# A change to a kernel

A Trainium2 kernel in raw Bass. Each change is traced through the code before it is run; then its result is given, and at the end why.

## The inputs

From the reference program:

~~~python
D_MODEL = 1024
BATCH = 1
SEQ = 256
DEPTH = 2
N_MIXERS = 4
D_FF = 2816
EPS = 1e-6
S5_GROUP = 16
S5_GROUPS = D_MODEL // S5_GROUP
S5_STATE = 64
DT_MIN = 1e-3
DT_MAX = 1e-1
CONV_W = 31
GM_CHUNK = 128
GM_E = 2 * D_MODEL
GM_HEADS = 8
HEAD_DIM = 64
AT_HEADS = D_MODEL // HEAD_DIM
PATTERNS = ((128, 1), (512, 4), (2048, 16))
N_PATTERNS = len(PATTERNS)
BLOCK = 128
NUM_BUCKETS = 32
MAX_DISTANCE = 2048
N_A_LAYERS = DEPTH // 2
N_B_LAYERS = DEPTH - N_A_LAYERS
ALPHA = (2.0 * DEPTH) ** 0.25
BETA = (8.0 * DEPTH) ** -0.25
LN_EPS = 1e-5
NEG_INF = -1e30
RET_HEADS = 4
RET_QK_DIM = D_MODEL // RET_HEADS
RET_V_DIM = 2 * D_MODEL // RET_HEADS
RET_CHUNK = 128
RET_IN = 2 * RET_HEADS * RET_QK_DIM + 2 * RET_HEADS * RET_V_DIM
NSA_HEADS = 16
NSA_GROUPS = 4
NSA_REP = NSA_HEADS // NSA_GROUPS
NSA_HEAD_DIM = D_MODEL // NSA_HEADS
N_BRANCH = 3
CMP_STRIDE = 16
CMP_LEN = 2 * CMP_STRIDE
CMP_HIDDEN = 256
SLC_BLOCK = 64
SLC_TOPK = 16
WINDOW = 512
Q_BLOCK = 128
PEER_HEADS = 8
def setup_inputs(seed=0):
    out = dict(first_inputs(seed))
    for name, value in second_inputs(seed + 1).items():
        if name != "x":
            out[name + "_2"] = value
    return out
def setup_inputs(seed=0):
    import zlib
    import numpy as np
    out = dict(_drawn_inputs(seed))
    spreads = {}
    factors = {'s5_a_re': 200.0,
     's5_b_glu': 8.0,
     'cv_b_in': 6.198,
     'cv_dw_b': 3.854,
     'cv_ln_b': 6.541,
     'cv_b_out': 4.499,
     'ada_b_2': 3.247,
     'kv_ada_b_2': 29.218,
     'cmp_pe_2': 8.0,
     'cmp_b1_2': 64.0,
     's5_a_im': 15.884,
     's5_log_dt': 15.933,
     's5_b_re': 23.762,
     's5_b_im': 24.406,
     's5_c_re': 23.658,
     's5_c_im': 24.693}
    for name, (base, spread) in spreads.items():
        noise = np.random.default_rng([zlib.crc32(name.encode()), seed]).standard_normal(out[name].shape)
        drawn = base * np.exp(spread * noise) if base else spread * noise
        out[name] = jnp.asarray(drawn.astype(out[name].dtype))
    for name, factor in factors.items():
        out[name] = (out[name] * factor).astype(out[name].dtype)
    return out
~~~

## The kernel

This version passes the check below. Parts that the changes do not touch are left out, as marked.

~~~python
from contextlib import ExitStack, contextmanager
import numpy as np
import concourse.bass as bass
from concourse import mybir
ALU = mybir.AluOpType
ACT = mybir.ActivationFunctionType
AX = mybir.AxisListType
F32 = mybir.dt.float32
F32R = mybir.dt.float32r
U32 = mybir.dt.uint32
I32 = mybir.dt.int32
P = 128
D = 1024
KC = D // P
T = 256
TT = T // P
FF = 2816
TILE = 1024
RING = 4
HALVES = 4
HALF = TILE // 2
EPS = 1e-6
# ... lines 23 to 26 left out
ST = D // GH * STATE // P
# ... lines 28 to 30 left out
NH = NG * NR
CS, CL, CHID = 16, 32, 256
NCMP = T // CS - 1
# ... lines 34 to 39 stand in the diff
MOD_AT = 10240
MOD_FFN01, MOD_FFN10, MOD_FFN11 = (0, 5, 14336), (5, 5, 19456), (10, 4, 16384)
COLS = {}
_at = 0
for _name, _n in (("norm_pre", 6 * KC), ("s5_d", KC), ("s5_b_glu", KC), ("cv_b_in", 2 * KC), ("cv_dw", TAPS * KC),
# ... lines 45 to 48 left out
ROWS = {}
for _i, _name in enumerate(["post00", "post01", "post02", "post10", "post11", "post12", "cv_b_out"]
                           + [f"ln_{a}{l}{j}" for l in range(2) for j in range(2) for a in "gb"]):
    ROWS[_name] = _i
class Kernel:
    pass
class Ring:
    def __init__(self, k, total):
        self.k, self.total = k, total
        self.landed = [k.nc.alloc_semaphore(f"landed{j}") for j in range(RING)]
        self.hi_done = k.nc.alloc_semaphore("hi_done")
# ... lines 60 to 66 stand in the diff
        return first
    def part(self, n, half, lo):
        return self.k.parts[:, (2 * n + half) % HALVES, lo, :]
    def raw(self, n, half):
        return self.k.ring[:, n % RING, half * HALF:(half + 1) * HALF]
    def wait_split(self, pe, n, half, i=0):
        pe.wait_ge(self.lo_done, 2 * n + half + 1 + 2 * RING * i)
    def wait_used(self, eng, n, more=0):
        eng.wait_ge(self.used, 2 * n + 2 + 2 * more)
    def split_hi(self, act, n, i=0):
        act.wait_ge(self.landed[n % RING], 16 * (n // RING + 1) + 16 * i)
        for half in range(2):
            if not known(i) or n >= 2:
                act.wait_ge(self.used, 2 * n + half - HALVES + 1 + 2 * RING * i)
            act.activation(self.part(n, half, 0), self.raw(n, half), ACT.Copy).then_inc(self.hi_done, 1)
    def split_lo(self, v, n, i=0):
        for half in range(2):
            v.wait_ge(self.hi_done, 2 * n + half + 1 + 2 * RING * i)
            v.tensor_tensor(self.part(n, half, 1), self.raw(n, half), self.part(n, half, 0).bitcast(F32),
                            ALU.subtract).then_inc(self.lo_done, 1)
    def lo_parts(self, eng, first, begin, end):
        if begin:
            eng.wait_ge(self.lo_done, 2 * (first + begin))
# ... lines 90 to 96 stand in the diff
        end = min(self.total, self.next + RING)
        n = self.issued
        def load(n, i=0):
            if not known(i) or n >= RING:
                sp.wait_ge(self.lo_done, 2 * (n - RING) + 2 + 2 * RING * i)
            sp.dma_start(self.k.ring[:, n % RING, :], self.k.dram["wts"][n + i * RING]).then_inc(self.landed[n % RING], 16)
# ... lines 103 to 105 left out
        turns = (end - n) // RING
        if turns > 1:
            with sp.Fori(0, turns) as i:
                for j in range(RING):
                    load(n + j, i)
            n += turns * RING
        while n < end:
# ... lines 113 to 120 stand in the diff
    k.stages += 1
    sems = {n: nc.alloc_semaphore(f"{n}_{k.stages}") for n in names.split()}
    with nc.Block(no_gpsimd_drain=True) as block:
        yield sems, block
    nc.clear_and_free_semaphores(list(sems.values()))
    nc.all_engine_barrier()
class Steps:
    def __init__(self, eng, sem):
        self.eng, self.sem, self.n = eng, sem, 0
    def done(self, ins):
        ins.then_inc(self.sem, 1)
        self.n += 1
    def wait(self):
        self.eng.wait_ge(self.sem, self.n)
    def link(self, ins):
        self.done(ins)
        self.wait()
def known(v):
    return isinstance(v, int)
# ... lines 140 to 147 left out
        first = full * unroll
    else:
        first = unroll
    for f in range(first, n):
        body(f, f % unroll, f // unroll)
def col(k, name, i):
    at = COLS[name]
    return k.cols[:, at + i:at + i + 1] if known(i) else k.cols[:, bass.ds(i + at, 1)]
def bc(ap, shape):
    return ap.broadcast_to(shape)
def to_columns(k, rms=None, mod=None):
    with stage(k, "squared eps_in rooted scaled normed turned dve hi") as (s, block):
        @block.sync
        def _(sp):
            k.w.stream(sp)
        @block.scalar
        def _(act):
            if rms is not None:
                for tt in range(TT):
                    act.activation(k.tmp[:, tt, :], k.x[:, tt, :], ACT.Square, scale=1.0 / 32,
                                   accum_out=k.stat[:, tt:tt + 1]).then_inc(s["squared"], 1)
                    act.wait_ge(s["eps_in"], tt + 1)
                    act.activation(k.stat[:, 4 + tt:5 + tt], k.stat[:, 2 + tt:3 + tt], ACT.Sqrt).then_inc(s["rooted"], 1)
            for kp in range(4):
                act.wait_ge(s["turned"], kp + 1)
                for kc in (2 * kp, 2 * kp + 1):
                    at = (kc % 2) * T
                    scale = col(k, "norm_pre", rms * KC + kc) if rms is not None else 1.0
                    act.activation(k.hT[:, 0, kc, :], k.ps[:, 4 + kp, at:at + T], ACT.Copy, scale=scale).then_inc(s["hi"], 1)
        @block.gpsimd
        def _(pool):
            if mod is not None:
                pool.wait_ge(s["scaled"], 1)
                pool.tensor_tensor(k.tmp[:, 0, :], k.tmp[:, 0, :], mod[1], ALU.add).then_inc(s["normed"], 1)
# ... lines 182 to 218 left out
        def _(sp):
            k.w.stream(sp)
        @block.tensor
        def _(pe):
            for c2 in range(KC // 2):
                for c in (2 * c2, 2 * c2 + 1):
                    for tt in range(TT):
                        at = (c % 2) * T + tt * P
                        last = pe.transpose(k.ps[:, 4 + c2, at:at + P], src[:, tt, c * P:(c + 1) * P], k.ident[:, :])
                last.then_inc(s["turned"], 1)
        two = lambda ap: ap.rearrange("p (c t) -> p c t", c=2)
        @block.scalar
        def _(act):
            for c2 in range(KC // 2):
                act.wait_ge(s["turned"], c2 + 1)
                act.activation(k.hT[:, 0, 2 * c2:2 * c2 + 2, :], two(k.ps[:, 4 + c2, :]), ACT.Copy).then_inc(s["hi"], 1)
        @block.vector
        def _(v):
            for c2 in range(KC // 2):
                v.wait_ge(s["hi"], c2 + 1)
                v.tensor_tensor(k.hT[:, 1, 2 * c2:2 * c2 + 2, :], two(k.ps[:, 4 + c2, :]),
                                k.hT[:, 0, 2 * c2:2 * c2 + 2, :].bitcast(F32), ALU.subtract)
def split_columns(k, src, n=KC):
    with stage(k, "hi") as (s, block):
        dst = [part(k, p, n, src.shape[2]) for p in range(2)]
        @block.sync
        def _(sp):
            k.w.stream(sp)
        @block.scalar
        def _(act):
            for h in range(2):
                c = slice(h * n // 2, (h + 1) * n // 2)
                act.activation(dst[0][:, c], src[:, c], ACT.Copy).then_inc(s["hi"], 1)
        @block.vector
        def _(v):
            for h in range(2):
                c = slice(h * n // 2, (h + 1) * n // 2)
                v.wait_ge(s["hi"], h + 1)
                v.tensor_tensor(dst[1][:, c], src[:, c], dst[0][:, c].bitcast(F32), ALU.subtract)
# ... lines 258 to 261 left out
        last = pe.matmul(out, a(x), b(y), start=start and x + y == 0, stop=stop and x == 1)
    return last
def residual_rms(k, row, coef, bias_row=None):
    with stage(k, "g_in b_in squared eps_in rooted dve biased") as (s, block):
        @block.sync
        def _(sp):
            sp.dma_start(k.row[:, 0, :], k.dram["rows"][ROWS[row]]).then_inc(s["g_in"], 16)
            if bias_row:
                sp.dma_start(k.row[:, 1, :], k.dram["rows"][ROWS[bias_row]]).then_inc(s["b_in"], 16)
            k.w.stream(sp)
        def y(b):
            if bias_row:
                return k.tmp[:, b // 2, (b % 2) * 512:(b % 2 + 1) * 512]
            return k.ps[:, b, :]
# ... lines 276 to 312 left out
def residual_ln(k, gate, ln_g, ln_b, early=()):
    with stage(k, "g_in b_in rooted eps_in centred gained dve") as (s, block):
        @block.sync
        def _(sp):
            sp.dma_start(k.row[:, 0, :], k.dram["rows"][ROWS[ln_g]]).then_inc(s["g_in"], 16)
            sp.dma_start(k.row[:, 1, :], k.dram["rows"][ROWS[ln_b]]).then_inc(s["b_in"], 16)
            k.w.stream(sp, early)
        @block.scalar
        def _(act):
            for tt in range(TT):
                act.wait_ge(s["eps_in"], tt + 1)
                act.activation(k.stat[:, 34 + tt:35 + tt], k.stat[:, 32 + tt:33 + tt], ACT.Sqrt).then_inc(s["rooted"], 1)
        @block.gpsimd
        def _(pool):
            pool.wait_ge(s["centred"], 1)
            pool.wait_ge(s["g_in"], 16)
            pool.wait_ge(s["b_in"], 16)
            pool.tensor_tensor(k.x[:, 0, :], k.x[:, 0, :], k.row[:, 0, :], ALU.mult).then_inc(s["gained"], 1)
            pool.wait_ge(s["gained"], 1)
            pool.tensor_tensor(k.x[:, 0, :], k.x[:, 0, :], k.row[:, 1, :], ALU.add)
        @block.vector
        def _(v):
            st = Steps(v, s["dve"])
            stats = lambda tt: k.stat[:, 12 * tt:12 * tt + 12]
            mean = lambda tt: k.stat[:, 24 + 2 * tt:25 + 2 * tt]
            def gated(tt):
# ... lines 339 to 349 left out
            def centre(tt):
                v.wait_ge(s["rooted"], tt + 1)
                st.link(v.reciprocal(k.stat[:, 36 + tt:37 + tt], k.stat[:, 34 + tt:35 + tt]))
                v.tensor_scalar(k.x[:, tt, :], k.x[:, tt, :], mean(tt), k.stat[:, 36 + tt:37 + tt],
                                ALU.subtract, ALU.mult).then_inc(s["centred"], 1)
# ... lines 355 to 362 left out
            v.wait_ge(s["g_in"], 16)
            v.wait_ge(s["b_in"], 16)
# ... lines 365 to 371 stand in the diff
            act_first(act)
# ... lines 373 to 392 stand in the diff
def row_product(k, pe, n, out, lhsT, start, stop, i=0):
    for half in range(2):
        k.w.wait_split(pe, n, half, i)
# ... lines 396 to 404 stand in the diff
        @block.tensor
        def _(pe):
# ... lines 407 to 425 stand in the diff
                g, kc = f // KC, f % KC
                if g >= 2 and kc == 0:
                    pe.wait_ge(s["stored"], 4 * (g - 1))
                row_product(k, pe, first + f, lambda tt, half: k.ps[:, 4 * (g % 2) + 2 * tt + half, :],
                            lambda lo, tt: k.hT[:, lo, kc, tt * P:(tt + 1) * P],
                            start and kc == 0, stop and kc == KC - 1)
        def after(act, f):
            if f % KC == KC - 1:
                g = f // KC
                k.w.wait_used(act, first + f)
# ... lines 436 to 442 stand in the diff
        self.k, self.row, self.rows, self.n = k, first_row, rows, KC * rows
        self.acc = [k.big[:, at + D * r:at + D * r + D] for r in range(rows)]
        self.issued = self.summed = 0
    def tile(self, m):
        at = MOD_AT + D * (m % MOD_BUFS)
        return self.k.big[:, at:at + D]
    def load(self, act, s):
# ... lines 450 to 453 left out
        if m % KC == 0:
            act.dma_start(self.acc[m // KC], self.k.dram["mod_bias"][self.row + m // KC]).then_inc(s["mod_bias"], 16)
        if m >= MOD_BUFS:
            act.wait_ge(s["mod_used"], m - MOD_BUFS + 1)
        act.dma_start(self.tile(m), self.k.dram["mod_wts"][self.row * KC + m]).then_inc(s[f"mod_landed{m % MOD_BUFS}"], 16)
    def add(self, v, s):
# ... lines 460 to 463 left out
        kc, acc = m % KC, self.acc[m // KC]
# ... lines 465 to 484 left out
class ModRows:
    def __init__(self, k, parts, kept, banks, s):
        self.k, self.kept, self.banks, self.s = k, kept, banks, s
        self.rows = [(p.row + r, p.acc[r]) for p in parts for r in range(p.rows)]
# ... lines 489 to 509 left out
class HeldUps:
    def __init__(self, k, n, func, dst, bank, s):
        self.k, self.n, self.func, self.dst, self.bank, self.s = k, n, func, dst, bank, s
        self.first = k.w.take(n)
    def tensor(self, pe):
        def item(f, j, i):
# ... lines 516 to 531 left out
def held_downs(k, items, src):
    first = k.w.take(items)
    with stage(k, "gated_hi gated") as (s, block):
        @block.sync
        def _(sp):
            k.w.stream(sp)
        @block.tensor
        def _(pe):
            def item(f, j, i):
                pe.wait_ge(s["gated"], f + 1)
                row_product(k, pe, first + j, lambda tt, half: k.ps[:, 2 * tt + half, :],
                            lambda lo, tt: k.gatedT[:, j % 2, lo, tt * P:(tt + 1) * P], known(f) and f == 0, False, i)
            rounds(pe, items, RING, item)
        @block.scalar
        def _(act):
            def item(f, j, i):
                k.w.split_hi(act, first + j, i)
            rounds(act, items, RING, item)
        @block.vector
        def _(v):
            def item(f, j, i):
                k.w.split_lo(v, first + j, i)
            rounds(v, items, RING, item)
        @block.gpsimd
        def _(pool):
            def item(f, j):
# ... lines 558 to 560 left out
                pool.tensor_tensor(k.gatedT[:, j % 2, 0, :], a, bc(k.iota[:, 0:1], [P, T]), ALU.subtract).then_inc(s["gated_hi"], 1)
                pool.wait_ge(s["gated_hi"], f + 1)
                pool.tensor_tensor(k.gatedT[:, j % 2, 1, :], a, k.gatedT[:, j % 2, 0, :].bitcast(F32),
                                   ALU.subtract).then_inc(s["gated"], 1)
            for f in range(items):
# ... lines 566 to 581 stand in the diff
        def _(pe):
            def up(f, bank, n, i):
# ... lines 584 to 590 stand in the diff
                            lambda lo, tt: k.gatedT[:, buf, lo, tt * P:(tt + 1) * P], start, stop, turns(i))
            def both(g, j, i):
                n = steady + j * per
                up(g + 2, (j + 2) % 4, n, i)
                down(g, j % 2, n + ups, i, start=start and known(g) and g == 0)
            up(0, 0, first, 0)
            up(1, 1, first + ups, 0)
# ... lines 598 to 609 stand in the diff
            post(0, 0)
            for g in range(items - 2):
                post(g + 1, (g + 1) % BODY)
# ... lines 613 to 620 stand in the diff
                post(g + 1, j + 1)
                for u in range(per):
                    split(eng, steady + j * per + u, turns(i))
            rounds(eng, items - 2, BODY, one)
            post(items - 1, items - 1)
# ... lines 626 to 628 left out
        def _(act):
            def item(f, j):
                if known(f) and f == 0:
                    k.w.wait_used(act, first + ups - 1)
                elif known(f) and f == 1:
                    k.w.wait_used(act, first + 2 * ups - 1)
                else:
                    k.w.wait_used(act, steady + ups - 1 - 2 * per, f * per)
                if not known(f) or f >= 2:
# ... lines 638 to 655 stand in the diff
                pool.wait_ge(s["multiplied"], f + 1)
                if not known(f) or f >= 2:
                    k.w.wait_used(pool, steady + per - 1 - 2 * per, f * per)
                pool.tensor_tensor(k.gatedT[:, j % 2, 0, :], k.acted[:, j % 2, :], bc(k.iota[:, 0:1], [P, T]),
                                   ALU.subtract).then_inc(s["gated_hi"], 1)
                pool.wait_ge(s["gated_hi"], f + 1)
                pool.tensor_tensor(k.gatedT[:, j % 2, 1, :], k.acted[:, j % 2, :], k.gatedT[:, j % 2, 0, :].bitcast(F32),
                                   ALU.subtract).then_inc(s["gated"], 1)
# ... lines 664 to 673 stand in the diff
    return k.big[:, 26624:26624 + 40 * ST].rearrange("p (n s) -> p n s", s=ST)
class ScanTables:
    sems = "bc_in dt_exp mag_exp red sines zeroed table"
    def __init__(self, k):
        big = k.big
# ... lines 679 to 689 left out
    def scalar(self, act, n, s):
        par = self.par
        if n == 0:
            for m, dst in enumerate(self.bc_in):
                act.dma_start(dst, self.k.dram["s5_bc"][m]).then_inc(s["bc_in"], 16)
# ... lines 695 to 709 left out
    def work(self, v, s):
        k, par, cosT, sinT, prod, bx, cx = self.k, self.par, self.cosT, self.sinT, self.prod, self.bx, self.cx
        st = Steps(v, s["table"])
        q = lambda n: par[:, n, :]
        tt = lambda o, a, b, op: st.link(v.tensor_tensor(q(o), q(a), q(b), op))
# ... lines 715 to 774 left out
        for n in range(8):
# ... lines 776 to 779 left out
            for r in range(many):
                rows = slice(r * ST // many, (r + 1) * ST // many)
                cb, sb = (bc(q(a)[:, rows].unsqueeze(2), [P, ST // many, m]) for a in (pc, psn))
# ... lines 783 to 813 left out
def s5(k):
    big = k.big
    uT = big[:, 0:2048].rearrange("p (c t) -> p c t", c=KC)
# ... lines 817 to 824 left out
    at, bt, zin = (big[:, 22528 + 512 * n:23040 + 512 * n] for n in range(3))
    z2 = [k.tmp[:, 0, 512 * n:512 * n + 512] for n in range(2)]
# ... lines 827 to 834 stand in the diff
            k.w.stream(sp)
        @block.tensor
        def _(pe):
            for n in range(2):
                for c in range(KC):
                    last = pe.transpose(k.ps[:, 2 * n + c // 4, (c % 4) * P:(c % 4 + 1) * P],
                                        bx[n][:, 4 * c:4 * c + 4, :].rearrange("p s h -> p (s h)"), k.ident[:, :])
                last.then_inc(s["turned"], 1)
        @block.vector
        def _(v):
            for n in range(2):
                v.wait_ge(s["turned"], n + 1)
                v.tensor_copy(bT[n], k.ps[:, 2 * n:2 * n + 2, :].rearrange("p b (c m) -> p (b c) m", m=P))
    with stage(k, "bu_ready bu_read dve zed by_cos by_sin back_re back_im y_ready y_read gel") as (s, block):
        @block.sync
        def _(sp):
            k.w.stream(sp)
        @block.tensor
        def _(pe):
            def bu(t):
                c, j = t // 4, t % 4
                rows = slice(32 * j, 32 * j + 32)
# ... lines 857 to 881 left out
        def _(v):
# ... lines 883 to 890 left out
            for t in range(ST):
                v.wait_ge(s["bu_ready"], t + 1)
                cb, sb = (bc(x[:, t, :].unsqueeze(1), [P, 2, T]) for x in (cosT, sinT))
# ... lines 894 to 915 left out
        def _(pool):
            for t in range(ST):
# ... lines 918 to 928 left out
                pool.tensor_tensor(st2[u][:, 0:T], ga[u][:, 0:T], gb[u][:, T:2 * T], ALU.subtract).then_inc(s["back_re"], 1)
                pool.tensor_tensor(st2[u][:, T:2 * T], ga[u][:, T:2 * T], gb[u][:, 0:T], ALU.add).then_inc(s["back_im"], 1)
        @block.scalar
        def _(act):
            for c in range(KC):
                act.wait_ge(s["y_ready"], 4 * c + 4)
                act.activation(yT[:, c, :], uT[:, c, :], ACT.Copy, scale=col(k, "s5_d", c)).then_inc(s["gel"], 1)
                act.wait_ge(s["gel"], c + 1)
                act.activation(cy[:, c, :], k.ps[:, c % 2, 0:T], ACT.Copy).then_inc(s["y_read"], 1)
    with stage(k, "sum") as (s, block):
        @block.vector
        def _(v):
            v.tensor_tensor(yT, yT, cy, ALU.add).then_inc(s["sum"], 1)
        @block.scalar
        def _(act):
            act.wait_ge(s["sum"], 1)
            act.activation(yT, yT, ACT.Gelu_apprx_tanh)
    split_columns(k, yT)
    project_columns(k, KC, lambda act, f, ps: act.activation(uT[:, f, :], ps, ACT.Sigmoid, bias=col(k, "s5_b_glu", f)))
    with stage(k, "gated") as (s, block):
        @block.vector
# ... lines 950 to 957 stand in the diff
    L = PAD + T
    a = big[:, 0:2048].rearrange("p (c t) -> p c t", c=KC)
    g = big[:, 2048:4096].rearrange("p (c t) -> p c t", c=KC)
    zp = big[:, 4096:4096 + KC * L].rearrange("p (c t) -> p c t", c=KC)
    z = big[:, 8192:10240].rearrange("p (c t) -> p c t", c=KC)
    sq = big[:, 10240:12288].rearrange("p (c t) -> p c t", c=KC)
# ... lines 964 to 973 stand in the diff
        def _(sp):
            k.w.stream(sp)
        @block.vector
        def _(v):
# ... lines 978 to 991 left out
            mean = bc(k.ps[:, 4, 0:T].unsqueeze(1), [P, KC, T])
            v.tensor_tensor(z, z, mean, ALU.subtract).then_inc(s["centred"], 1)
# ... lines 994 to 997 left out
            v.wait_ge(s["rooted"], 1)
# ... lines 999 to 1012 left out
        def _(act):
            mod.scalar(act)
            act.wait_ge(s["dve"], 4)
            act.activation(sd, sd, ACT.Sqrt).then_inc(s["rooted"], 1)
            act.wait_ge(s["normed"], 1)
# ... lines 1018 to 1025 stand in the diff
    big = k.big
    view = lambda at, c, n: big[:, at:at + c * n].rearrange("p (c t) -> p c t", c=c)
    raw = view(0, 16, T)
# ... lines 1029 to 1034 left out
    half = view(22528, 8, T)
    prob = view(24576, 2, 384)
    to_columns(k, mod=(mod_row(k, 1), mod_row(k, 0)))
# ... lines 1038 to 1045 left out
    with stage(k, "dve scored decayed summed eps_in rooted done_ scaled " + MOD_SEMS) as (s, block):
        mod = ModRows(k, mods, k.tmp[0:1, 0, :], (6,), s)
        @block.sync
        def _(sp):
            k.w.stream(sp)
        @block.vector
        def _(v):
# ... lines 1053 to 1057 left out
            cb, sb = (bc(rope[:, n, :].unsqueeze(1), [P, 8, T]) for n in range(2))
# ... lines 1059 to 1094 left out
        def _(act):
            mod.scalar(act)
            for h in range(RH):
                act.wait_ge(s["eps_in"], h + 1)
                act.activation(k.stat[:, 34:36], k.stat[:, 32:34], ACT.Sqrt).then_inc(s["rooted"], 1)
# ... lines 1100 to 1128 left out
        project_rows(k, start=h == 0, stop=h == 1)
    residual_ln(k, mod_row(k, 2), "ln_g00", "ln_b00")
def peer(k, layer, sc, sh):
    big = k.big
# ... lines 1133 to 1146 left out
    W = big.rearrange("p (i t) -> p i t", i=PK)
# ... lines 1148 to 1150 left out
    to_columns(k, mod=(sc, sh))
# ... lines 1152 to 1154 left out
        beside = HeldUps(k, HELD, func, W[:, PK - HELD:, :], 6, s)
        @block.sync
        def _(sp):
            k.w.stream(sp)
        @block.gpsimd
        def _(pool):
            beside.lo_parts(pool, 0, HELD_POOL)
# ... lines 1162 to 1245 left out
    groups = T // 4
# ... lines 1247 to 1254 left out
        def _(sp):
            k.w.stream(sp)
# ... lines 1257 to 1331 left out
    big = k.big
# ... lines 1333 to 1340 left out
    to_columns(k, mod=(mod(1), mod(0)))
# ... lines 1342 to 1347 left out
    first = k.w.take(4)
    with stage(k, "blocked") as (s, block):
        @block.sync
        def _(sp):
            k.w.stream(sp)
# ... lines 1353 to 1369 left out
        def _(v):
            for c in range(2):
                for m in range(16):
                    v.tensor_scalar(blk[:, c, m, :].rearrange("p (g n) -> p g n", g=NG),
                                    kvs[:, 4 * c:4 * c + 4, 2 * m:2 * m + CS * (NCMP - 1) + 1:CS],
                                    col(k, "cmp_pe", 16 * c + m), None, ALU.add).then_inc(s["blocked"], 1)
    split_columns(k, blk.rearrange("p c m n -> p (c m) n"), 32)
    first = k.w.take(8)
# ... lines 1378 to 1380 left out
        def _(sp):
            sp.dma_start(w2k, k.dram["cmp_w2k"]).then_inc(s["w2_in"], 16)
            sp.dma_start(w2v, k.dram["cmp_w2v"]).then_inc(s["w2_in"], 16)
            k.w.stream(sp)
# ... lines 1385 to 1443 left out
def nsa(k):
    big = k.big
# ... lines 1446 to 1458 left out
    to_columns(k, mod=(mod_row(k, 1), mod_row(k, 0)))
    project_columns(k, KC, lambda act, f, ps: act.activation(qT[:, f, :], ps, ACT.Copy, scale=float(HD) ** -0.5),
                    [(mask, k.dram["mask"]), (cmask, k.dram["cmask"])])
    first = k.w.take(1)
    with stage(k, "") as (s, block):
        @block.sync
        def _(sp):
            k.w.stream(sp)
# ... lines 1467 to 1481 left out
    for qt in range(TT):
# ... lines 1483 to 1488 left out
            def _(sp):
                k.w.stream(sp)
# ... lines 1491 to 1525 left out
            def _(act):
                act.wait_ge(s["maxed"], 1)
                act.activation(cs[:, :, 0:NCMP], cs[:, :, 0:NCMP], ACT.Exp).then_inc(s["exped"], 1)
        with stage(k, "scored dve minned exped weighed turned back summed stored") as (s, block):
            @block.sync
            def _(sp):
                k.w.stream(sp)
# ... lines 1533 to 1597 left out
            def _(act):
                for h in range(NH + 5):
                    if h < NH:
# ... lines 1601 to 1603 left out
                        for b in range(2):
                            act.activation(pr[:, h % 2, b * nk:(b + 1) * nk], sm[:, h % 2, b * nk:(b + 1) * nk], ACT.Exp,
                                           bias=small[:, h % 2, 2 + b:3 + b],
                                           accum_out=small[:, h % 2, 4 + b:5 + b]).then_inc(s["exped"], 1)
# ... lines 1608 to 1612 left out
                    if h >= 5 and h % 2 == 1:
                        act.wait_ge(s["summed"], h - 3)
                        act.activation(oT[:, (h - 5) // 2, qs], k.ps[:, ((h - 5) // 2) % 2, 0:P], ACT.Copy).then_inc(s["stored"], 1)
# ... lines 1616 to 1618 left out
def build(nc, dram, out, total):
    with ExitStack() as ctx:
        def sb(name, shape, dt=F32):
            return ctx.enter_context(nc.sbuf_tensor(name, shape, dt))
        k = Kernel()
        k.nc, k.stages, k.dram = nc, 0, dram
        k.ring = sb("ring", [P, RING, TILE])
        k.x = sb("x", [P, TT, D])
        k.hT = sb("hT", [P, 2, KC, T], F32R)
        k.parts = sb("parts", [P, HALVES, 2, HALF], F32R)
        k.tmp = sb("tmp", [P, TT, D])
        k.big_t = sb("big", [P, PK * T])
        k.big = k.big_t[:, :]
        k.g2 = sb("g2", [P, D])
        k.cols = sb("cols", [P, NCOLS])
        k.ident = sb("ident", [P, P])
        k.iota = sb("iota", [P, P])
        k.acted = sb("acted", [P, 2, T])
        k.gatedT = sb("gatedT", [P, 2, 2, T], F32R)
        k.pickT = sb("pickT", [P, 3, T])
# ... lines 1639 to 1644 stand in the diff
        k.mod_rows = nc.dram_tensor("mod_rows", (14, D), F32).ap()
        k.kT = k.big[:, 16384:18432].rearrange("p (c t) -> p c t", c=8)
        k.val = k.big[:, 15360:16384].rearrange("p (c n) -> p c n", c=TT)
        k.kcT = k.big[:, 15104:15164]
        k.vc = k.big[:, 14848:15104]
        with stage(k, "in_ par_in") as (s, block):
            @block.scalar
            def _(act):
                par = s5_par(k)
                for n in (A_RE, A_IM, DT):
                    act.dma_start(par[:, n, :], dram["s5_par"][n]).then_inc(s["par_in"], 16)
                act.wait_ge(s["in_"], 64)
                act.activation(k.c_act[:, :], k.cols[:, COLS["c"]:COLS["c"] + KC], ACT.Silu)
                act.wait_ge(s["par_in"], 48)
# ... lines 1659 to 1664 stand in the diff
                sp.dma_start(k.cols[:, :], k.dram["cols_in"]).then_inc(s["in_"], 16)
                sp.dma_start(k.ident[:, :], k.dram["ident_in"]).then_inc(s["in_"], 16)
                sp.dma_start(k.iota[:, :], k.dram["iota_in"]).then_inc(s["in_"], 16)
                k.w.stream(sp)
                sp.wait_ge(s["in_"], 64)
        def mod_dst(j):
# ... lines 1671 to 1680 stand in the diff
            lambda: (peer(k, 1, mod_row(k, 4), mod_row(k, 3)), residual_ln(k, k.g2, "ln_g11", "ln_b11")),
        ]
# ... lines 1683 to 1686 left out
            def _(sp):
                sp.dma_start(out.rearrange("(a p) n -> p a n", p=P), k.x[:, :, :]).then_inc(s["out_done"], 16)
                sp.wait_ge(s["out_done"], 16)
# ... lines 1690 to 1700 left out
def lay_out(a):
# ... lines 1702 to 1743 left out
    parts = [cols(a["norm_pre"]), cols(a["s5_d"]), cols(a["s5_b_glu"]), cols(a["cv_b_in"]), cols(a["cv_dw"]),
             cols(a["cv_dw_b"]), cols(a["cv_ln_g"]), cols(a["cv_ln_b"]), cols(a["c_2"]), cols(a["cmp_b1_2"]),
             cols(a["cmp_pe_2"])]
    rows = [a["norm_post"].reshape(6, D), a["cv_b_out"].reshape(1, D)]
# ... lines 1748 to 1750 left out
    rows = np.concatenate(rows)
# ... lines 1752 to 1785 left out
    dram = {n: nc.dram_tensor(n, v.shape, mybir.dt.from_np(v.dtype), kind="ExternalInput").ap() for n, v in arrays.items()}
# ... lines 1787 to 1797 left out
~~~

## The check

Each version is built for the chip and then run in the instruction-level simulator with its race detector on. The run must end, and the outputs must be finite and agree with the reference within bounds. A version can fail by a data race, a semaphore race, a deadlock, NaN or inf, wrong values, a read of memory that it has not written, or a refusal by the build. The simulator fills memory that was never written with NaN and refuses most reads of bytes that still belong to an earlier tile. The race detector takes semaphore waits and drains, with what follows from them, as order. Queue order serves between TensorE's matmuls and transposes, except in the row-tile case below; on another engine it does not order a compute instruction's write after an earlier compute instruction's read, whatever the distance. It also counts as data races, when nothing orders them, two engines on one PSUM bank and 32-partition quadrant, reads included; two matmuls from different row tiles of one tiling mode into one bank and quadrant; and two Pool instructions in which different Q7 cores both read or both write the same 16 partitions, the cores being counted from each operand's start partition. A wait on an engine's compute instruction covers its earlier compute instructions. Most reads of SBUF or PSUM bytes last written under another tensor's name are refused, padding included.

## Change 1, to the kernel above

~~~diff
--- before.py
+++ after.py
@@ -34,6 +34,7 @@
 PH, PK, PTOP = 8, 128, 16
 ON_VECTOR, ON_GPSIMD, ON_SCALAR = (0, 1), (2,), (3,)
 HELD = 40
+WARM = 0
 HELD_POOL = 36
 HELD_EXP = 28
 MOD_BUFS = 4
@@ -60,7 +61,7 @@
         self.lo_done = k.nc.alloc_semaphore("lo_done")
         self.used = k.nc.alloc_semaphore("used")
         self.early = k.nc.alloc_semaphore("early")
-        self.issued = self.next = self.n_early = 0
+        self.issued = self.next = self.n_early = self.split_to = 0
     def take(self, n):
         first = self.next
         self.next += n
@@ -90,7 +91,7 @@
         def tile(f, j, i):
             self.split_lo(eng, first + begin + j, i)
         rounds(eng, end - begin, RING, tile)
-    def stream(self, sp, early=()):
+    def stream(self, sp, early=(), late=()):
         for dst, src in early:
             sp.dma_start(dst, src).then_inc(self.early, 16)
             self.n_early += 16
@@ -113,8 +114,13 @@
             load(n)
             n += 1
         self.issued = end
-        if early:
+        for dst, src in late:
+            sp.dma_start(dst, src).then_inc(self.early, 16)
+            self.n_early += 16
+        if early or late:
             sp.wait_ge(self.early, self.n_early)
+    def split_before(self, first):
+        return max(0, self.split_to - first)
 @contextmanager
 def stage(k, names):
     nc = k.nc
@@ -365,7 +371,96 @@
             v.wait_ge(s["centred"], 2)
             st.link(v.tensor_tensor(k.x[:, 1, :], k.x[:, 1, :], k.row[:, 0, :], ALU.mult))
             v.tensor_tensor(k.x[:, 1, :], k.x[:, 1, :], k.row[:, 1, :], ALU.add)
-def splitting(k, block, first, n, after=None, act_first=None):
+def row_at(k, n):
+    return k.big[:, 1024 * n:1024 * n + 1024]
+def row_loads(k, *names):
+    return [(row_at(k, n), k.dram["rows"][ROWS[name]]) for n, name in enumerate(names)]
+class Entry:
+    sems = "e_biased e_squared e_rooted e_updated e_normed e_turned e_hi e_lo e_dve"
+    def __init__(self, k, pre, post=False, coef=1.0, bias=False):
+        self.k, self.pre, self.post, self.coef, self.bias = k, pre, post, coef, bias
+    def enter(self, s, block, first):
+        k, post, pre = self.k, self.post, self.pre
+        mean_y, mean_x, root_y, root_x, inv_y, inv_x = (lambda tt, at=at: k.stat[:, at + tt:at + tt + 1]
+                                                        for at in (0, 2, 4, 6, 8, 10))
+        y = lambda tt: k.tmp[:, tt, :] if self.bias else k.ps[:, 2 * tt:2 * tt + 2, :].rearrange("p b n -> p (b n)")
+        junk = k.ps[:, 4:6, :].rearrange("p b n -> p (b n)")
+        yg = lambda tt: k.big[:, 2048 + 1024 * tt:3072 + 1024 * tt]
+        turned = lambda kc: k.ps[:, kc // 2, (kc % 2) * T:(kc % 2) * T + T]
+        @block.scalar
+        def _(act):
+            n = 0
+            def root(out, mean, src, scale, eps):
+                nonlocal n
+                act.activation(junk, src, ACT.Square, scale=1.0 / 32, accum_out=mean).then_inc(s["e_squared"], 1)
+                n += 1
+                act.wait_ge(s["e_squared"], n)
+                act.activation(out, mean, ACT.Sqrt, scale=scale, bias=eps).then_inc(s["e_rooted"], 1)
+            if post:
+                for tt in range(TT):
+                    if self.bias:
+                        act.wait_ge(s["e_biased"], 2 * tt + 2)
+                    root(root_y(tt), mean_y(tt), y(tt), 1.0 / self.coef ** 2, k.eps[:, 0:1] if self.coef == 1 else k.eps[:, 1:2])
+            for tt in range(TT):
+                if post:
+                    act.wait_ge(s["e_updated"], tt + 1)
+                root(root_x(tt), mean_x(tt), k.x[:, tt, :], 1.0, k.eps[:, 0:1])
+            k.w.split_hi(act, first + 1)
+            for kc in range(KC):
+                act.wait_ge(s["e_turned"], kc // 2 + 1)
+                act.activation(k.hT[:, 0, kc, :], turned(kc), ACT.Copy, scale=col(k, "norm_pre", pre * KC + kc)).then_inc(s["e_hi"], 1)
+        @block.vector
+        def _(v):
+            st = Steps(v, s["e_dve"])
+            rooted = 0
+            half = lambda ap, h: ap[:, h * HALF:(h + 1) * HALF]
+            def gain(tt, h):
+                src = half(k.tmp[:, tt, :], h) if self.bias else k.ps[:, 2 * tt + h, :]
+                st.done(v.tensor_tensor(half(yg(tt), h), src, half(row_at(k, 0), h), ALU.mult))
+            def update(tt):
+                v.wait_ge(s["e_rooted"], tt + 1)
+                st.link(v.reciprocal(inv_y(tt), root_y(tt)))
+                v.scalar_tensor_tensor(k.x[:, tt, :], yg(tt), inv_y(tt), k.x[:, tt, :], ALU.mult,
+                                       ALU.add).then_inc(s["e_updated"], 1)
+            if post:
+                if self.bias:
+                    for tt in range(TT):
+                        for h in range(2):
+                            v.tensor_tensor(half(k.tmp[:, tt, :], h), k.ps[:, 2 * tt + h, :], half(row_at(k, 1), h),
+                                            ALU.add).then_inc(s["e_biased"], 1)
+                    v.wait_ge(s["e_biased"], 2 * TT)
+                gain(0, 0)
+                gain(0, 1)
+                gain(1, 0)
+                update(0)
+                gain(1, 1)
+                update(1)
+                rooted = TT
+                v.wait_ge(s["e_updated"], TT)
+            for tt in range(TT):
+                v.wait_ge(s["e_rooted"], rooted + tt + 1)
+                st.link(v.reciprocal(inv_x(tt), root_x(tt)))
+                v.tensor_scalar(k.tmp[:, tt, :], k.x[:, tt, :], inv_x(tt), None, ALU.mult).then_inc(s["e_normed"], 1)
+            for kc in range(KC):
+                v.wait_ge(s["e_hi"], kc + 1)
+                v.scalar_tensor_tensor(k.hT[:, 1, kc, :], turned(kc), col(k, "norm_pre", pre * KC + kc),
+                                       k.hT[:, 0, kc, :].bitcast(F32), ALU.mult, ALU.subtract).then_inc(s["e_lo"], 1)
+        @block.tensor
+        def _(pe):
+            warm(k, pe, WARM if post else 0, 6)
+            for tt in range(TT):
+                pe.wait_ge(s["e_normed"], tt + 1)
+                for kc in range(KC):
+                    last = pe.transpose(turned(kc)[:, tt * P:(tt + 1) * P], k.tmp[:, tt, kc * P:(kc + 1) * P], k.ident[:, :])
+                    if tt == TT - 1 and kc % 2 == 1:
+                        last.then_inc(s["e_turned"], 1)
+def warm(k, pe, n, bank):
+    for j in range(n):
+        pe.matmul(k.ps[:, bank + j % 2, :], k.parts[:, 0, 0, 0:P], k.parts[:, 0, 0, :], start=True, stop=True)
+def splitting(k, block, first, n, after=None, act_first=None, entry=None, ahead=0):
+    done = k.w.split_before(first)
+    done_hi = max(done, 2) if entry else done
+    k.w.split_to = first + n + ahead
     @block.scalar
     def _(act):
         if act_first:
@@ -373,20 +468,32 @@
         for f in range(n):
             if after and f >= 2:
                 after(act, f - 2)
-            k.w.split_hi(act, first + f)
+            if f >= done_hi:
+                k.w.split_hi(act, first + f)
+        if ahead:
+            k.w.split_hi(act, first + n)
         if after:
             for f in range(max(n - 2, 0), n):
                 after(act, f)
+        if ahead:
+            load_root_table(k, act)
     @block.vector
     def _(v):
         def tile(f, j, i):
-            k.w.split_lo(v, first + j, i)
+            if not known(f) or f >= done:
+                k.w.split_lo(v, first + j, i)
         rounds(v, n, RING, tile)
-def column_product(k, pe, n, out, i=0):
+        if ahead:
+            k.w.split_lo(v, first + n)
+def load_root_table(k, act):
+    act.activation(k.stat[:, 39:40], k.eps[:, 0:1], ACT.Sqrt)
+def column_product(k, pe, n, out, i=0, columns=None):
     for half in range(2):
         k.w.wait_split(pe, n, half, i)
         for q in range(KC // 2):
             kc = half * (KC // 2) + q
+            if columns:
+                pe.wait_ge(columns, kc + 1)
             last = products(pe, out, lambda lo: k.w.part(n, half, lo)[:, q * P:(q + 1) * P],
                             lambda lo: k.hT[:, lo, kc, :], start=kc == 0, stop=kc == KC - 1)
         last.then_inc(k.w.used, 1)
@@ -396,9 +503,11 @@
         for tt in range(TT):
             last = products(pe, out(tt, half), lambda lo: lhsT(lo, tt), lambda lo: k.w.part(n, half, lo), start, stop)
         last.then_inc(k.w.used, 1)
-def project_columns(k, n, evacuate, early=()):
+def project_columns(k, n, evacuate, early=(), entry=None):
     first = k.w.take(n)
-    with stage(k, "stored") as (s, block):
+    with stage(k, "stored " + (entry.sems if entry else "")) as (s, block):
+        if entry:
+            entry.enter(s, block, first)
         @block.sync
         def _(sp):
             k.w.stream(sp, early)
@@ -407,19 +516,20 @@
             def tile(f, j, i):
                 if not known(f) or f >= 4:
                     pe.wait_ge(s["stored"], f - 3)
-                column_product(k, pe, first + j, k.ps[:, 4 + j % 4, 0:T], i)
+                column_product(k, pe, first + j, k.ps[:, 4 + j % 4, 0:T], i,
+                               s["e_lo"] if entry and known(f) and f == 0 else None)
             rounds(pe, n, RING, tile)
         def after(act, f):
             k.w.wait_used(act, first + f)
             evacuate(act, f, k.ps[:, 4 + f % 4, 0:T]).then_inc(s["stored"], 1)
-        splitting(k, block, first, n, after)
-def project_rows(k, groups=1, evacuate=None, start=True, stop=True):
+        splitting(k, block, first, n, after, entry=entry)
+def project_rows(k, groups=1, evacuate=None, start=True, stop=True, ahead=0, late=()):
     n = KC * groups
     first = k.w.take(n)
     with stage(k, "stored") as (s, block):
         @block.sync
         def _(sp):
-            k.w.stream(sp)
+            k.w.stream(sp, (), late)
         @block.tensor
         def _(pe):
             for f in range(n):
@@ -436,7 +546,7 @@
                 for tt in range(TT):
                     for half in range(2):
                         evacuate(act, g, tt, half, k.ps[:, 4 * (g % 2) + 2 * tt + half, :]).then_inc(s["stored"], 1)
-        splitting(k, block, first, n, after if evacuate else None)
+        splitting(k, block, first, n, after if evacuate else None, ahead=ahead)
 class ModAccumulation:
     sems = "mod_bias mod_used mod_landed0 mod_landed1 mod_landed2 mod_landed3"
     def __init__(self, k, first_row, rows, at):
@@ -566,16 +676,22 @@
                 item(f, f % 2)
 def mod_loads(k, dst, first, n):
     return [(dst(j), bc(k.mod_rows[first + j:first + j + 1, :], [P, D])) for j in range(n)]
-def gated_mlp(k, items, ups, func, factor, early=(), start=True, beside=None):
+def gated_mlp(k, items, ups, func, factor, early=(), start=True, beside=None, entry=None, ahead=0, late=()):
     per = ups + 1
     n_tiles = per * items
     first = k.w.take(n_tiles)
     steady = first + 2 * ups
     BODY = 4
-    with stage(k, "activated multiplied gated_hi gated " + (beside.sems if beside else "")) as (s, block):
+    done = k.w.split_before(first)
+    done_hi = max(done, 2) if entry else done
+    k.w.split_to = first + n_tiles + ahead
+    names = ["activated multiplied gated_hi gated"] + [x.sems for x in (beside, entry) if x]
+    with stage(k, " ".join(names)) as (s, block):
+        if entry:
+            entry.enter(s, block, first)
         @block.sync
         def _(sp):
-            k.w.stream(sp, early)
+            k.w.stream(sp, early, late)
         def turns(i):
             return i * (BODY * per // RING)
         @block.tensor
@@ -584,7 +700,8 @@
                 if not known(f) or f >= 4:
                     pe.wait_ge(s["multiplied"], f - 3)
                 for u in range(ups):
-                    column_product(k, pe, n + u, k.ps[:, 4 + bank, u * T:(u + 1) * T], turns(i))
+                    column_product(k, pe, n + u, k.ps[:, 4 + bank, u * T:(u + 1) * T], turns(i),
+                                   s["e_lo"] if entry and known(f) and f == 0 and u == 0 else None)
             def down(f, buf, n, i, start=False, stop=False):
                 pe.wait_ge(s["gated"], f + 1)
                 row_product(k, pe, n, lambda tt, half: k.ps[:, 2 * tt + half, :],
@@ -598,12 +715,13 @@
             rounds(pe, items - 2, BODY, both)
             for f in (items - 2, items - 1):
                 down(f, f % 2, first + n_tiles - items + f, 0, stop=f == items - 1)
-        def splits_beside(eng, split, post, work):
+        def splits_beside(eng, split, post, work, done):
             at = 0
             def some(n):
                 nonlocal at
                 for _ in range(n):
-                    split(eng, first + at, 0)
+                    if at >= done:
+                        split(eng, first + at, 0)
                     work(eng, at, s)
                     at += 1
             some(2 * ups)
@@ -613,8 +731,8 @@
                 some(per)
             post(items - 1, (items - 1) % BODY)
             some(2)
-        def splits(eng, split, post):
-            for n in range(2 * ups):
+        def splits(eng, split, post, done):
+            for n in range(done, 2 * ups):
                 split(eng, first + n, 0)
             post(0, 0)
             def one(g, j, i):
@@ -638,18 +756,23 @@
                     act.wait_ge(s["gated"], f - 1)
                 act.activation(k.acted[:, j % 2, :], k.ps[:, 4 + j % 4, 0:T], func).then_inc(s["activated"], 1)
             if beside:
-                splits_beside(act, k.w.split_hi, item, beside.scalar)
+                splits_beside(act, k.w.split_hi, item, beside.scalar, done_hi)
             else:
-                splits(act, k.w.split_hi, item)
+                splits(act, k.w.split_hi, item, done_hi)
+            if ahead:
+                k.w.split_hi(act, first + n_tiles)
+                load_root_table(k, act)
         @block.vector
         def _(v):
             def item(f, j):
                 v.wait_ge(s["activated"], f + 1)
                 v.tensor_tensor(k.acted[:, j % 2, :], k.acted[:, j % 2, :], factor(f, j % 4), ALU.mult).then_inc(s["multiplied"], 1)
             if beside:
-                splits_beside(v, k.w.split_lo, item, beside.vector)
+                splits_beside(v, k.w.split_lo, item, beside.vector, done)
             else:
-                splits(v, k.w.split_lo, item)
+                splits(v, k.w.split_lo, item, done)
+            if ahead:
+                k.w.split_lo(v, first + n_tiles)
         @block.gpsimd
         def _(pool):
             def item(f, j, i):
@@ -664,10 +787,9 @@
             if beside:
                 beside.gpsimd(pool, s)
             rounds(pool, items, BODY, item)
-def ffn(k, i, j, early=(), beside=None):
-    to_columns(k, rms=3 * i + 2 * j)
-    gated_mlp(k, FF // P, 2, ACT.Silu, lambda f, b: k.ps[:, 4 + b, T:2 * T], early, beside=beside)
-    residual_rms(k, f"post{i}{2 * j}", 0.5)
+def ffn(k, i, j, entry, early=(), beside=None, ahead=1):
+    gated_mlp(k, FF // P, 2, ACT.Silu, lambda f, b: k.ps[:, 4 + b, T:2 * T], early, beside=beside, entry=entry, ahead=ahead,
+              late=row_loads(k, f"post{i}{2 * j}") if ahead else ())
 (A_RE, A_IM, DT, S5_MAG, TH, RED, KQ, SINH, COS, SIN, AB_RE, AB_IM, NR_, DEN, T0, T1, T2, T3, F_RE, F_IM) = range(20)
 POW = 20
 def s5_par(k):
@@ -827,8 +949,7 @@
     st2 = [k.tmp[:, 1, 512 * n:512 * n + 512] for n in range(2)]
     ga = [k.g2[:, 0:512], k.g2[:, 512:1024]]
     gb = [big[:, 24064:24576], k.acted[:, :, :].rearrange("p b t -> p (b t)")]
-    to_columns(k, rms=1)
-    project_columns(k, KC, lambda act, f, ps: act.activation(uT[:, f, :], ps, ACT.Copy))
+    project_columns(k, KC, lambda act, f, ps: act.activation(uT[:, f, :], ps, ACT.Copy), entry=Entry(k, 1, True, 0.5))
     with stage(k, "turned") as (s, block):
         @block.sync
         def _(sp):
@@ -950,8 +1071,7 @@
         def _(v):
             v.tensor_tensor(yT, yT, uT, ALU.mult).then_inc(s["gated"], 1)
     split_columns(k, yT)
-    project_rows(k)
-    residual_rms(k, "post01", 1.0)
+    project_rows(k, ahead=1, late=row_loads(k, "post01"))
 def conv(k, mods):
     big = k.big
     PAD = TAPS - 1
@@ -964,10 +1084,10 @@
     mean_w = big[:, 12288:12416]
     sd = big[:, 12416:12672]
     rstd = big[:, 12672:12928]
-    to_columns(k, rms=4)
     both = big[:, 0:4096].rearrange("p (c t) -> p c t", c=2 * KC)
     project_columns(k, 2 * KC, lambda act, f, ps: act.activation(
-        both[:, f, :], ps, ACT.Identity if f < KC else ACT.Sigmoid, bias=col(k, "cv_b_in", f)))
+        both[:, f, :], ps, ACT.Identity if f < KC else ACT.Sigmoid, bias=col(k, "cv_b_in", f)),
+                    entry=Entry(k, 4, True, 0.5))
     with stage(k, "dve tap mean_in centred squared_ var_in rooted normed " + MOD_SEMS) as (s, block):
         mod = ModRows(k, mods, k.g2[0:1, :], (6, 2), s)
         @block.sync
@@ -1018,8 +1138,7 @@
             for f in range(KC):
                 act.activation(sq[:, f, :], z[:, f, :], ACT.Silu, scale=col(k, "cv_ln_g", f), bias=col(k, "cv_ln_b", f))
     split_columns(k, sq)
-    project_rows(k)
-    residual_rms(k, "post11", 1.0, bias_row="cv_b_out")
+    project_rows(k, ahead=1, late=row_loads(k, "post11", "cv_b_out"))
 def mod_row(k, j):
     return k.big[:, 26624 + 1024 * j:27648 + 1024 * j]
 def retention(k, mods):
@@ -1639,6 +1758,7 @@
         k.stat = sb("stat", [P, 40])
         k.c_act = sb("c_act", [P, KC])
         k.ones = sb("ones", [P, 1])
+        k.eps = sb("eps", [P, 2])
         k.ps = ctx.enter_context(nc.psum_tensor("ps", [P, 8, 512], F32))
         k.row = k.big[:, 24576:26624].rearrange("p (a n) -> p a n", a=2)
         k.w = Ring(k, total)
@@ -1659,6 +1779,8 @@
             @block.vector
             def _(v):
                 v.memset(k.ones[:, :], 1.0)
+                v.memset(k.eps[:, 0:1], EPS)
+                v.memset(k.eps[:, 1:2], 4 * EPS)
             @block.sync
             def _(sp):
                 sp.dma_start(k.x[:, :, :], k.dram["x_in"].rearrange("(a p) n -> p a n", p=P)).then_inc(s["in_"], 16)
@@ -1671,10 +1793,11 @@
             return k.g2[:, :] if j == 5 else mod_row(k, j)
         mods = [ModAccumulation(k, *rows) for rows in (MOD_FFN01, MOD_FFN10, MOD_FFN11)]
         steps = [
-            lambda: ffn(k, 0, 0, beside=ScanTables(k)), lambda: s5(k), lambda: ffn(k, 0, 1, beside=mods[0]),
-            lambda: ffn(k, 1, 0, beside=mods[1]), lambda: conv(k, mods[:2]),
-            lambda: ffn(k, 1, 1, mod_loads(k, mod_dst, 0, 6), beside=mods[2]),
-            lambda: retention(k, mods[2:]),
+            lambda: ffn(k, 0, 0, Entry(k, 0), beside=ScanTables(k)), lambda: s5(k),
+            lambda: ffn(k, 0, 1, Entry(k, 2, True), beside=mods[0]),
+            lambda: ffn(k, 1, 0, Entry(k, 3, True, 0.5), beside=mods[1]), lambda: conv(k, mods[:2]),
+            lambda: ffn(k, 1, 1, Entry(k, 5, True, bias=True), mod_loads(k, mod_dst, 0, 6), beside=mods[2], ahead=0),
+            lambda: (residual_rms(k, "post12", 0.5), retention(k, mods[2:])),
             lambda: (peer(k, 0, mod_row(k, 4), mod_row(k, 3)),
                      residual_ln(k, k.g2, "ln_g01", "ln_b01", mod_loads(k, lambda j: mod_row(k, j), 6, 2))),
             lambda: (shared_kv(k, mod_loads(k, mod_dst, 8, 6)), nsa(k)),
~~~

### Trace

1. The diff, hunk by hunk.
 - `WARM = 0`, and `split_to = 0` in `Ring`.
 - `stream(..., late)`: extra DMAs after the ring loads, on `early`. `split_before` is new.
 - `residual_ln` is untouched. New `row_at`/`row_loads` place rows in `big[:, 0:2048]`.
 - New `Entry`: ACT, DVE and PE code on `stat[0:12]`, `tmp`, `big[2048:4096]`, PSUM banks 0-5, `hT` and nine `e_` semaphores.
 - `warm`; `splitting` with `done`, `done_hi` and `ahead`; `load_root_table` on `stat[39]`.
 - `column_product(columns)` waits on `e_lo`. `project_columns`, `project_rows` and `gated_mlp` between them take `entry`, `ahead` and `late`.
 - `ffn`, `s5` and `conv` drop `to_columns`/`residual_rms` and use `Entry`.
 - `k.eps` is [P,2], 8 bytes per partition, with two memsets. `steps` is rewritten.

2. Does `k.eps` have a writer before its first read? `v.memset(k.eps[:, 0:1], EPS)` and the `4 * EPS` one run in the "in_ par_in" stage, which `stage` ends with `nc.all_engine_barrier()`. The first reader is the ACT Sqrt in ffn(0,0), so this closes. With coef 0.5, root = sqrt(4·mean + 4·EPS), whose reciprocal is 0.5/sqrt(mean + EPS). With coef 1 column 0 gives EPS. The arithmetic is right.

3. The first `Entry` is `Entry(k, 0)`, post False. ACT runs Square of `x[:,0]` into `junk` (banks 4, 5) with its sum into `stat[2]`, and `e_squared` becomes 1. It waits for 1 and runs Sqrt into `stat[6]`, making `e_rooted` 1. tt = 1 repeats with 2. The second write of `junk` follows the wait on the first Square. DVE waits `rooted + tt + 1` = 1, then 2, takes the linked reciprocal and writes `tmp[:, tt]`, `e_normed` 1 and 2. These counts agree.

4. PE: `warm` with 0 issues nothing. At `e_normed` 1, eight transposes go to columns 0:128 of each half bank; at 2, eight more. `e_turned` rises at kc = 1, 3, 5, 7, reaching 4. ACT waits `kc // 2 + 1`: 1,1,2,2,3,3,4,4. So ACT reads bank 0 only after both tt of kc 0 and 1, while PE may be writing bank 1. PE against ACT closes by bank.

5. Can ACT and DVE be in one bank together in this conversion? `turned(kc)` is bank `kc // 2`, so kc = 0 and kc = 1 are both bank 0, columns 0:256 and 256:512. ACT after kc = 0 increments `e_hi` to 1, waits `e_turned` >= 1 (already met) and reads bank 0 for kc = 1. DVE does `v.wait_ge(s["e_hi"], kc + 1)`, which for kc = 0 is 1, and then reads `turned(0)` in bank 0. ACT for kc = 1 waits for no `e_lo`, and DVE for kc = 0 does not wait for `e_hi` 2.
 Nothing orders ACT's read for kc = 1 with DVE's read for kc = 0. Both cover all 128 partitions. The Trainium skill's PSUM page says that two engines in one bank and quadrant collide even at disjoint columns, reads against reads included. The middle trip is the same: kc = 4 on DVE and kc = 5 on ACT, bank 2. The last is kc = 6 and 7, bank 3. At odd kc DVE waits for both, so only the even ones are exposed. This is a bank race in the very first mlp stage.

6. With post True, as in `s5`'s `Entry(k, 1, True, 0.5)`, is there another? ACT's first instruction is Square of `y(0)`, banks 0 and 1. DVE's first is `gain(0, 0)`, reading `k.ps[:, 0, :]`, with no wait in front. Both follow the stage barrier at once. `gain(0,1)` reads bank 1 and `gain(1,0)` bank 2, still before `update(0)` first waits on `e_rooted`. The same bank rule is broken.
 With bias True, `gain` and ACT read `tmp` instead. The PSUM additions precede `e_biased`, and SBUF reads do not conflict, so that form closes.

7. Is the weight split of the first tiles complete? For ffn(0,0), `first` = 0 and `split_to` = 0, so `done` = 0 and `done_hi` = max(0, 2) = 2. `Entry` issues only `k.w.split_hi(act, first + 1)`, which is tile 1, writing `parts` slots 2 and 3 and raising `hi_done` to 2. `splits_beside` for ACT starts splitting at `at` = 2. The printed setup stage only streams the ring loads and splits nothing, so tile 0 gets no high part.
 On DVE `done` = 0, so `split_lo(0)` runs. It waits `hi_done` >= 1, which tile 1's increment meets, and then reads `part(0, 0, 0)` = `parts[:, 0, 0, :]`, never written. That is a second fault: an unwritten read.

8. Does it stall before that read? DVE reaches it after its own `e_lo` loop. ACT's tile 2 waits `used` >= 1, which PE supplies after DVE's low split of tile 0 half 0. `split_lo(1)` then waits 3, given by tile 2. The stream runs on with the count one tile late, until the last low split waits for a `hi_done` two increments above the total. A hang would thus come at the end of the stage, far behind the unwritten read.

9. Later handoffs. ffn(0,0) has `ahead` = 1, so `split_to` is one past the next `first`, and `done` = 1 in `s5`. `Entry` splits `first + 1` high, `done_hi` = 2, and DVE starts low at 1. These agree. The same holds for s5 to ffn(0,1), ffn(0,1) to ffn(1,0), and into and out of conv. Only the start lacks its predecessor.

10. `junk` against PE products: the first column product waits `e_lo` kc + 1, which follows `e_hi` and so both ACT Squares. Bank 4 is free by then. PE's transposes overwrite banks 0-3 only after `e_normed` 1, which follows DVE's gains and, through `e_rooted`, ACT's Squares of y. That closes.

11. `late` loads: `sp.wait_ge(self.early, self.n_early)` waits for the cumulative total of all outstanding loads, so no partial sum satisfies it. In `s5` they land on `uT` after its last reader's stage. In ffn(0,0) their overlap with `ScanTables` depends on left-out offsets.

12. Weighing. Three faults stand: the ACT/DVE bank race in `turned` (step 5), the unwritten high part of tile 0 (step 7) and the bank race on y (step 6). DVE's low part for kc = 0 comes before `split_lo(0)` in DVE's program, in the same first stage, and its conflicting partner is ACT's very next conversion. The bank race should be met first, the unwritten `parts` read just after it. The forecast is a data race on a PSUM bank, with the unwritten read as the nearest alternative.

Verdict before the run: it fails with a data race (chance of passing: 3 in 100).

### Result

The version failed with a data race.

~~~text
PsumBankConflict: PSUM bank conflict (core 0): DVE READ(ps) and the earlier Activation READ(ps) both use PSUM bank 0, partitions 0-31, and nothing orders them: the earlier instruction is Activation instruction #12 and engine DVE is only synchronized with Activation instructions through #11.
Prior Instruction I-119 : ACT Activation wait:S[e_turned_2]>=1 out=[dt.float32r@hT_set+256:[[4096, 128], [1, 256]]] in=[dt.float32@ps_set+256:[[4096, 128], [1, 256]], 0, dt.float32@cols_set+1:[[396, 128], [1, 1]], 0] func=ActivationFunctionType.Copy  update:S[e_hi_2]++1
Current Instruction I-143 : DVE TensorScalarPtr wait:S[e_hi_2]>=1 out=[dt.float32r@hT_set+2048:[[4096, 128], [1, 256]]] in=[dt.float32@ps_set:[[4096, 128], [1, 256]], dt.float32@cols_set:[[396, 128], [1, 1]], dt.float32@hT_set:[[4096, 128], [1, 256]]] op0=AluOpType.mult reverse0=False op1=AluOpType.subtract reverse1=False apply_transpose=False is_tensor_scalar_addr=False is_scalar_tensor_tensor=True is_tensor_tensor_scan=False negate_second_output=False  update:S[e_lo_2]++1
~~~

## Trying a fix

Step 5 found it: I-119 is the `kc = 1` read at `ps_set+256`, Activation #12; I-143 is DVE's `kc = 0` read, whose `e_hi_2` >= 1 covers only #11. The repair must wait out both conversions per bank. Steps 6 and 7 need curing too.

~~~diff
--- before.py
+++ after.py
@@ -406,4 +406,6 @@
                     act.wait_ge(s["e_updated"], tt + 1)
                 root(root_x(tt), mean_x(tt), k.x[:, tt, :], 1.0, k.eps[:, 0:1])
+            if not post:
+                k.w.split_hi(act, first)
             k.w.split_hi(act, first + 1)
             for kc in range(KC):
@@ -416,4 +418,6 @@
             half = lambda ap, h: ap[:, h * HALF:(h + 1) * HALF]
             def gain(tt, h):
+                if not self.bias:
+                    v.wait_ge(s["e_squared"], tt + 1)
                 src = half(k.tmp[:, tt, :], h) if self.bias else k.ps[:, 2 * tt + h, :]
                 st.done(v.tensor_tensor(half(yg(tt), h), src, half(row_at(k, 0), h), ALU.mult))
@@ -443,5 +447,5 @@
                 v.tensor_scalar(k.tmp[:, tt, :], k.x[:, tt, :], inv_x(tt), None, ALU.mult).then_inc(s["e_normed"], 1)
             for kc in range(KC):
-                v.wait_ge(s["e_hi"], kc + 1)
+                v.wait_ge(s["e_hi"], 2 * (kc // 2) + 2)
                 v.scalar_tensor_tensor(k.hT[:, 1, kc, :], turned(kc), col(k, "norm_pre", pre * KC + kc),
                                        k.hT[:, 0, kc, :].bitcast(F32), ALU.mult, ALU.subtract).then_inc(s["e_lo"], 1)
~~~

`e_hi` at 2, 4, 6 and 8 leaves each bank to DVE while ACT moves to the next. `e_squared` at 1 and 2 hands banks 0 and 1, then 2 and 3, to `gain`. The opening `Entry` now splits tiles 0 and 1, so `hi_done` follows tile order. None of the waits forms a cycle. The remaining risk lies in left-out offsets: `late` rows in `big[:, 0:1024]` beside `ScanTables`, and `yg` in `big[:, 2048:4096]` in `s5`. Chance of passing: 73 in 100.

The patched version passed the check.

The pass confirms the patched version in the check; it was not run on a chip. The patch cures the bank race. DVE gives up its overlap with ACT's second copy in each bank, and `gain` its start beside the Square of the same `y`. The sentence before the patch that the repair "must wait out both conversions per bank" is too strong: separate banks for kc 0 and 1 would also serve that pair, and so would an ACT wait on `e_lo` before its second copy in the bank. No run tested the `e_squared` wait or the added `split_hi` alone.

## Why change 1 failed

The deciding rule is in the message and on the Trainium skill's PSUM page: two engines may not use one bank and quadrant at once, reads included, even at disjoint columns. Before the change this conversion was the work of `to_columns`, whose DVE waits are left out. The printed sibling beside it copies a whole bank in one ACT instruction and lets DVE wait `s["hi"]` once per bank. A chip would be harmed too: the PSUM page measured `PSUM_COLLISION` and wrong data for ScalarE-read against VectorE-read.

The trace in hindsight. The forecast of the trace was right, and step 5 decided it. Step 8 is false about where the hang would come. ACT does `some(2 * ups)`, `post(0, 0)` and `post(1, 1)` before it splits tile 4. Without tile 0, `hi_done` stands at 6 after tiles 1 to 3. DVE's `split_lo` of tile 3 waits for 7, while ACT's item 1 waits `k.w.wait_used(act, first + 2 * ups - 1)`, the use of tile 3. The stage would hang there, near its start and not at its end.

The first run stopped before the faults of steps 6 and 7 and before any hang, so neither was shown by a run of its own. The patched version mends both places: `gain` waits `e_squared`, and `Entry` splits tile 0 where `post` is False. Step 11 left the `ScanTables` overlap open on left-out offsets. The passing run reported no race there.

To carry over. When a conversion is pipelined between ScalarE and VectorE out of PSUM, list the bank and quadrants of each item and check that waits order every two accesses of the two engines to one bank and quadrant, in either direction. A wait for the item consumed does not order the first engine's next read in that bank.
